# A change to a kernel

A Trainium2 kernel in raw Bass. Each change is traced through the code before it is run; then its result is given, and at the end why.

## The inputs

From the reference program:

~~~python
D_MODEL = 1024
BATCH = 1
SEQ = 1024
DEPTH = 1
CHUNK = 64
GMLP_BLOCK = 128
GMLP_WIDTH = D_MODEL
GMLP_GROUPS = 8
GMLP_GROUP_DIM = GMLP_WIDTH // GMLP_GROUPS
CONV_WIDTH = D_MODEL
CONV_K = 3
PEER_HEADS = 8
PEER_KEY_DIM = 256
PEER_HALF = PEER_KEY_DIM // 2
PEER_N_KEYS = 128
PEER_N_EXPERTS = PEER_N_KEYS * PEER_N_KEYS
PEER_TOPK = 16
PEER_TOKEN_BLOCK = 128
IN_COLS = 2 * GMLP_WIDTH + 3 * CONV_WIDTH + 2 * D_MODEL
DEEPNORM_ALPHA = (2.0 * DEPTH) ** 0.25
DEEPNORM_BETA = (8.0 * DEPTH) ** -0.25
LN_EPS = 1e-5
kernel_name = "hybrid_gmlp_shortconv_peer_deepnorm_adaln"
_drawn_inputs = setup_inputs
def setup_inputs(seed: int = 0) -> dict:
    key = jax.random.key(seed)
    ks = jax.random.split(key, 24)
    nrm = lambda k, shape, s: jax.random.normal(k, shape, jnp.float32) * s
    L, D = DEPTH, D_MODEL
    gate_bias = jnp.concatenate([jnp.zeros((2 * D,)), jnp.ones((D,))] * 2)
    return {
        "x": nrm(ks[0], (BATCH, SEQ, D), 1.0),
        "c": nrm(ks[1], (BATCH, D), 1.0),
        "w_cond": nrm(ks[2], (L, D, 6 * D), 0.5 * D ** -0.5),
        "b_cond": gate_bias[None] + nrm(ks[3], (L, 6 * D), 0.02),
        "w_in": nrm(ks[4], (L, D, IN_COLS), D ** -0.5),
        "gmlp_ln_g": 1.0 + nrm(ks[5], (L, GMLP_WIDTH), 0.05),
        "gmlp_ln_b": nrm(ks[6], (L, GMLP_WIDTH), 0.02),
        "w_spatial": nrm(ks[7], (L, GMLP_GROUPS, GMLP_BLOCK, GMLP_BLOCK), GMLP_BLOCK ** -0.5),
        "b_spatial": 1.0 + nrm(ks[8], (L, GMLP_GROUPS, GMLP_BLOCK), 0.1),
        "conv_w": nrm(ks[9], (L, CONV_K, CONV_WIDTH), CONV_K ** -0.5),
        "p_a": nrm(ks[10], (L, GMLP_WIDTH, D), DEEPNORM_BETA * GMLP_WIDTH ** -0.5),
        "p_b": nrm(ks[11], (L, CONV_WIDTH, D), DEEPNORM_BETA * CONV_WIDTH ** -0.5),
        "w_o": nrm(ks[12], (L, D, D), DEEPNORM_BETA * D ** -0.5),
        "ln1_g": 1.0 + nrm(ks[13], (L, D), 0.05),
        "ln1_b": nrm(ks[14], (L, D), 0.02),
        "w_q_peer": nrm(ks[15], (L, D, PEER_HEADS * PEER_KEY_DIM), D ** -0.5),
        "sub_keys": nrm(ks[16], (L, PEER_HEADS, 2, PEER_N_KEYS, PEER_HALF), PEER_HALF ** -0.5),
        "expert_u": nrm(ks[17], (L, PEER_N_EXPERTS, D), D ** -0.5),
        "expert_v": nrm(ks[18], (L, PEER_N_EXPERTS, D), DEEPNORM_BETA),
        "ln2_g": 1.0 + nrm(ks[19], (L, D), 0.05),
        "ln2_b": nrm(ks[20], (L, D), 0.02),
    }
def setup_inputs(seed=0):
    import zlib
    import numpy as np
    out = dict(_drawn_inputs(seed))
    spreads = {}
    factors = {'gmlp_ln_b': 4.299, 'ln2_b': 2.951}
    for name, (base, spread) in spreads.items():
        noise = np.random.default_rng([zlib.crc32(name.encode()), seed]).standard_normal(out[name].shape)
        drawn = base * np.exp(spread * noise) if base else spread * noise
        out[name] = __import__('jax').numpy.asarray(drawn.astype(out[name].dtype))
    for name, factor in factors.items():
        out[name] = (out[name] * factor).astype(out[name].dtype)
    return out
~~~

## The kernel

This version passes the check below. Parts that the changes do not touch are left out, as marked.

~~~python
from contextlib import ExitStack
import numpy as np
import concourse.bass as bass
from concourse import mybir
ALU = mybir.AluOpType
ACT = mybir.ActivationFunctionType
F32 = mybir.dt.float32
F16 = mybir.dt.float16
U32 = mybir.dt.uint32
I32 = mybir.dt.int32
AX_X = mybir.AxisListType.X
P = 128
D = 1024
S = 1024
KD = D // P
GROUPS = 8
HEADS = 8
NKEYS = 128
TOPK = 16
# ... lines 20 to 29 left out
NBLK = {"A": 3, "B": 5}
FIRST = {"A": 0, "B": 3}
NTOK = {x: NBLK[x] * P for x in "AB"}
NB = S // P
DB = NBLK["B"]
SB = NBLK["A"]
# ... lines 36 to 39 left out
FRONT = {"V": 0, "C": 4, "U": 16, "M": 20, "O": 36, "Q": 40}
COUNT = {"V": 4, "C": 12, "U": 4, "M": 16, "O": 4, "Q": 8}
def _order():
    order = [("A", kind, u) for kind in "VCUMO" for u in range(COUNT[kind])]
    order += [("B", "V", u) for u in range(4)]
    order.append(("B", "C", 0))
    c = 1
    for h in range(HEADS):
        order.append(("A", "Q", h))
        for _ in range(1 + (h % 2) * (h < 6)):
            order.append(("B", "C", c))
            c += 1
    order += [("B", "C", u) for u in range(c, 12)]
# ... lines 53 to 55 left out
    for h in range(2, HEADS):
# ... lines 57 to 66 left out
def _tiles():
    at, first, number = 0, [], []
    for x, kind, u in UNITS:
        if kind == "W":
            k = 0
        elif kind in "VO":
            k = NBLK[x]
# ... lines 74 to 82 left out
FIRST_HEADS = [(h, j, lo, hi) for lo, hi in ((0, 256), (256, 512), (512, 640)) for h in range(2) for j in range(2)]
HEADS_H = {2: (KD, KD + 4), 4: (KD + 4, 2 * KD), 5: (2 * KD, 2 * KD + 4), 6: (2 * KD + 4, 3 * KD)}
def done_tile(n):
    x, kind, u = UNITS[n]
    if (x, kind) == ("B", "O"):
        return T_O + 4 * (DB - 1) + u + 1
# ... lines 89 to 92 left out
    seen, at = [0] * NW, {}
# ... lines 94 to 100 left out
    seen, at = [0] * NW, {}
# ... lines 102 to 110 left out
def split_beside(n):
    late = N_OF["A", "U", 0]
    return [n + NW - 1] if n < late else [n + NW - 1, n + NW] if n == late else [n + NW]
H_AT = {("A", "M", 13): ("HB", 0, 4), ("A", "M", 14): ("HB", 4, 8), ("A", "M", 15): ("HB", 8, 12),
        ("A", "O", 0): ("HB", 12, 16), ("B", "V", 3): ("H2A", 0, 4), ("B", "C", 0): ("H2A", 4, 8)}
# ... lines 116 to 118 left out
X_HA = 0
X_MIX_A = X_HA + KD
X_MOD = X_MIX_A + 2 * SB
X_HB = X_MOD + 1
X_H2A = X_HB + 2 * KD
X_QA = X_H2A + KD
X_MIX_B = X_QA + HEADS * QT["A"]
X_H2B = X_MIX_B + 2 * DB
X_QB = X_H2B + 3 * KD
X_IDX = X_QB + HEADS * QT["B"]
X_G = X_IDX + 6
X_END = X_G + NT // 4
def _h_set(x, first_x, first_h, shift, split):
    return {"x": x, "shift": shift, "x0": first_x, "h0": first_h,
            "tiles": [(k, lo, hi) for lo, hi in split for k in range(KD)]}
H_SET = {"HA": _h_set("A", X_HA, 0, 0, SPLIT["A"]), "HB": _h_set("B", X_HB, KD, 0, SPLIT["B"]),
         "H2A": _h_set("A", X_H2A, 3 * KD, 2, SPLIT["A"]), "H2B": _h_set("B", X_H2B, 4 * KD, 2, SPLIT_H2B)}
N_H = 7 * KD
X_MIX = {"A": X_MIX_A, "B": X_MIX_B}
X_Q = {"A": X_QA, "B": X_QB}
N_SPREAD = NT // 32
E_SPREAD = 2 * NGRP - N_SPREAD - 4
SPREAD_A = {("A", "Q", 1): 0, ("B", "C", 3): 1, ("A", "Q", 3): 2, ("B", "C", 6): 3, ("A", "Q", 5): 4,
# ... lines 142 to 149 stand in the diff
        k["B", "Q", h] = 2 + (h > 1)
    for e in range(2 * NGRP):
        k["B", "E", e] = 2 + e % 2 if e < E_SPREAD - 4 else 2
    groups = NGRP - 2
    left = SLOTS - sum(k.values())
    for g in range(groups):
        k["B", "W", 2 * g] = left * (g + 1) // groups - left * g // groups
    return k
SECTION = _sections()
SEC_UNITS = [u for u in UNITS if u in SECTION]
# ... lines 160 to 166 stand in the diff
    for c in range(len(SEC_UNITS)):
        rows += [("u", s, c) for s in SEC_U[c]] + [("v", s, c) for s in SEC_V[c]]
# ... lines 169 to 180 stand in the diff
    if kind == "E" and u > E_SPREAD + N_SPREAD:
        return "last"
    if kind == "E" and u >= E_SPREAD:
        return "spread"
    if kind == "E":
        return "rank" if u < E_SPREAD - 2 else "gates"
    return "rank" if kind == "Q" and u >= 2 else "own"
def _places():
    last, seen, places, at = {}, {}, [], 0
    for m, (_, _, c) in enumerate(ROWS):
        ring = BUFFERS[_buffers_of(SEC_UNITS[c])]
        r = min(ring, key=lambda i: last.get(i, -1))
        places.append((r, last.get(r), seen.get(r, 0)))
        last[r], seen[r] = m, seen.get(r, 0) + 1
    return places
PLACES = _places()
PHASE = [_buffers_of(SEC_UNITS[c]) for _, _, c in ROWS]
LAST_DOT = max(m for m, row in enumerate(ROWS) if row[0] == "u")
FRONT_ROWS = max(m for m, (r, _, _) in enumerate(PLACES) if 4 <= r < 8) + 1
RANK_ROWS = max(m for m, (r, _, _) in enumerate(PLACES) if r in (8, 9) and PHASE[m] == "rank") + 1
SPREAD_ROWS = max(m for m, (r, _, _) in enumerate(PLACES) if r in (10, 11)) + 1
SHARED = ((1, 0), (4, 0), (2, 1))
OUT_ORDER = [(b, half) for half in range(2) for b in range(DB)]
# ... lines 204 to 207 left out
FINISH += [((b, half), (N_MAIN, N_MAIN + 1)) for b in range(2, DB) for half in range(2)]
# ... lines 209 to 212 left out
def trunk_layer(nc, x, c_row, w_cond, b_col, w_front, ln_g, ln_b, w_spat, b_spat, conv_w,
                ln1_g, ln1_b, keys_t, u_units, v_units, u_rows, v_rows, ln2_g, ln2_b, out):
    with ExitStack() as ctx:
# ... lines 216 to 225 left out
        acc_sp = sb("acc_sp", [P, SB, D])
# ... lines 227 to 231 left out
        iota_jk = sb("iota_jk", [P, TOPK, TOPK], F16)
# ... lines 233 to 248 left out
        weight_sp = sb("weight_sp", [P, SLOTS])
        gate_sp = sb("gate_sp", [P, SLOTS])
        idx_sp = sb("idx_sp", [P, SLOTS], U32)
        def zone(at, n, dt=F32):
# ... lines 253 to 256 left out
        acc_flat = acc_sp[:, :, :].rearrange("p a d -> p (a d)")
# ... lines 258 to 261 left out
        xt = {"A": acc_sp[:, :, :], "B": v3(R1[:, :], DB)}
        x2 = {"A": v3(rows_flat[:, 0:3072], SB), "B": v3(zone(R2, 5120), DB)}
# ... lines 264 to 284 left out
        def rank_views(nb, big, small, keys):
# ... lines 286 to 299 left out
            return {
                "qb": [v3(at["qb0"], 2), v3(at["qb1"], 2)],
                "sc": [bhk(at["sc0"], NKEYS), bhk(at["sc1"], NKEYS)],
                "sc2": bhk(at["sc2"], NKEYS),
                "cand": v3(at["cand"][:, 0:NCAND * nb], nb), "cand2": v3(at["cand"][:, NCAND * nb:2 * NCAND * nb], nb),
                "cmp": at["cmp"][:, 0:128 * nb].bitcast(F16).rearrange("p (b j k) -> p b j k", b=nb, j=TOPK),
# ... lines 306 to 310 left out
                "vals": bhk(at["vals"], TOPK), "idx": bhk(at["idx"].bitcast(U32), TOPK),
# ... lines 312 to 314 left out
                "keys": v3(keys, 2 * HEADS),
            }
        def by_head(ap, nb):
            return ap.rearrange("p (b h k) -> p b h k", b=nb, h=HEADS)
        rk = {"A": rank_views(SB, rows_flat, acc_flat, zone(R3 + 3072, 2048)),
              "B": rank_views(DB, zone(R2, 6400), zone(R2 + 6400, 4880), zone(R2 + 11280, 2048))}
        def by_slot(ap):
            return ap.rearrange("p (h k b) -> p b h k", h=HEADS, b=SB)
        idx_f = idx_sp[:, :].bitcast(F32)
        i1_all = {"A": by_slot(weight_sp[:, :]), "B": by_head(zone(R2 + 13328, 640), DB)}
        i2_all = {"A": by_slot(idx_f), "B": by_head(zone(R2 + 13968, 640), DB)}
        s_all = {"A": by_slot(gate_sp[:, :]), "B": by_head(zone(R2 + 14608, 640), DB)}
# ... lines 327 to 360 left out
        x_in = {"A": sem("xA_in"), "B": sem("xB_in")}
        x2_in = {"A": sem("x2A_in"), "B": sem("x2B_in")}
# ... lines 363 to 368 left out
        bs_in = sem("bs_in")
# ... lines 370 to 373 left out
        x1_stored = {"A": sem("x1A_stored"), "B": sem("x1B_stored")}
# ... lines 375 to 399 left out
        x_free = [sem(f"x_free{i}") for i in range(4)]
# ... lines 401 to 409 left out
        gate_ready = sem("gate_ready")
        slots_ready = sem("slots_ready")
        h2_ready = sem("h2_ready")
        acc_zeroed = sem("acc_zeroed")
# ... lines 414 to 426 left out
        dve_step = sem("dve_step")
# ... lines 428 to 433 left out
        V_LAST = {x: T_OF[N_OF[x, "V", 3]] + NBLK[x] for x in "AB"}
        O_LAST = {"A": T_OF[N_OF["A", "O", 3]] + SB, "B": T_O + 4 * DB}
        M_LAST = {x: done_tile(N_OF[x, "M", 15]) for x in "AB"}
        Q_LAST = {x: done_tile(N_OF[x, "Q", 7]) for x in "AB"}
        E_LAST = done_tile(N_OF["B", "E", 2 * NGRP - 1])
        R_XA, R_VA, R_XB, R_OA, R_HA, R_VB = range(6)
        R_OB = 6
        R_END = R_OB + 2 * DB
        EVA, EVB, EVC = {"A": 0, "B": 10}, {"A": 0, "B": 18}, {"A": 0, "B": 8}
        @block.sync
        def _(sp):
# ... lines 445 to 490 left out
            sp.dma_start(bs_b.rearrange("p g i -> p (g i)"), b_spat.partition_broadcast(P)).then_inc(bs_in, 16)
# ... lines 492 to 499 left out
            sp.wait_ge(x_free[X_MOD % 4], X_MOD // 4 + 1)
            sp.dma_start(mod_dram, modT[0:48, :]).then_inc(mod_stored, 16)
            sp.wait_ge(tile_ready, M_LAST["A"])
# ... lines 503 to 523 left out
            for n in range(n_a + 6, n_o + 4):
                load(n)
                if n == N_OF["B", "U", 0]:
                    sp.wait_ge(mod_stored, 16)
                    sp.dma_start(bs_b.rearrange("p g i -> p (g i)"), b_spat.partition_broadcast(P)).then_inc(bs_in, 16)
                if n == N_OF["B", "M", 8]:
                    sp.wait_ge(norm_ready, 5)
                    sp.wait_ge(x_ready, X_MIX_B + 2 * DB)
# ... lines 532 to 534 left out
            sp.wait_ge(tile_ready, M_LAST["B"])
# ... lines 536 to 538 left out
            for b in range(DB):
# ... lines 540 to 573 left out
            sp.wait_ge(x1_stored["A"], 16)
            sp.wait_ge(x1_stored["B"], 16 * DB)
            sp.wait_ge(row_used, LAST_DOT + 1)
            sp.dma_start(par_end[:, 0, :], mod_row[5 * D:6 * D].partition_broadcast(P)).then_inc(end_in, 16)
            sp.dma_start(par_end[:, 1, :], ln2_g.partition_broadcast(P)).then_inc(end_in, 16)
            sp.dma_start(par_end[:, 2, :], ln2_b.partition_broadcast(P)).then_inc(end_in, 16)
            sp.wait_ge(prod_ready, NGRP)
            for b in range(NB):
                sp.dma_start(x_end[b], x1_dram[b]).then_inc(x_end_in, 16)
            for i, b in enumerate(CLOSE_ORDER):
                sp.wait_ge(y_ready, i + 1)
                sp.dma_start(out[b * P:(b + 1) * P, :], x_end[b]).then_inc(out_stored, 16)
            sp.wait_ge(out_stored, 16 * NB)
        @block.gpsimd
        def _(pool):
            pool.memset(ident[:, :], 0.0).then_inc(zeroed, 1)
            pool.wait_ge(zeroed, 1)
            pool.affine_select(out=ident[:, :], in_=ident[:, :], compare_op=ALU.not_equal, fill=1.0, base=0,
                               pattern=[[-1, P]], channel_multiplier=1).then_inc(ident_ready, 1)
            pool.iota(iota_i[:, :], pattern=[[1, P]], base=0, channel_multiplier=0).then_inc(ident_ready, 1)
            for i in range(2):
                pool.wait_ge(ws_in, 16 * (i + 1))
                pool.memset(ws_t[64:P, :, 0:64], 0.0).then_inc(mask_ready, 1)
# ... lines 597 to 605 stand in the diff
                    if PHASE[m] == "gates":
                        pool.wait_ge(x_ready, X_IDX)
                    if PHASE[m] == "spread":
                        pool.wait_ge(oh_keys_ready, 1)
                    if PHASE[m] == "last":
                        pool.wait_ge(oh_ready, 8 * N_SPREAD)
                    if PHASE[m] == "out":
                        for i in range(4):
                            pool.wait_ge(a_stored[i], 16 * 16)
                if before is not None:
                    pool.wait_ge(row_used, before + 1)
                pool.indirect_dma_start(row_at[r], None, u_rows if table == "u" else v_rows,
                                        bass.IndirectOffsetOnAxis(ap=idx_sp[:, slot:slot + 1], axis=0)
                                        ).then_inc(row_in[r], 16)
        @block.scalar
        def _(act):
            def activation(dst, src, func=ACT.Copy, scale=1.0):
                return nc.scalar.activation(dst, src, func, scale=scale)
            def make_hi(n):
                if n >= len(UNITS) or not CONVERTED[n]:
                    return
                v = V_OF[n]
                act.wait_ge(stage_in[v % 2], 16 * (v // 2 + 1))
# ... lines 629 to 649 left out
            def h_hi_tiles(name, lo, hi):
                h = H_SET[name]
                for i in range(lo, hi):
# ... lines 653 to 660 left out
                    nc.scalar.activation(h_hi[h["x"]][:, k, first * P:last * P], psX[a % 4][:, 0:n], ACT.Identity,
                                         bias=shift, scale=scale).then_inc(x_free[a % 4], 1)
            def gelu_dots(c):
                k = len(SEC_U[c])
                if k:
                    act.wait_ge(row_used, ROW_OF["u", SEC_U[c][-1]] + 1)
                    d = dots[:, c % 8, 0:k]
                    activation(d, d, ACT.Gelu_apprx_tanh).then_inc(gelu_ready, 1)
            def scores(x, h):
                if h >= 2:
                    act.wait_ge(sc_used, (HEADS if x == "B" else 0) + h - 1)
                flat = rk[x]["sc"][h % 2].rearrange("p b h k -> p (b h k)")
                for i in range(QT[x]):
                    a = X_Q[x] + QT[x] * h + i
                    n = min(HT, 256 * NBLK[x] - HT * i)
                    wait_x(act, a)
                    activation(flat[:, HT * i:HT * i + n], psX[a % 4][:, 0:n]).then_inc(x_free[a % 4], 1)
            def spread_keys(x, h):
                k = rk[x]
                act.wait_ge(sc_used, (HEADS if x == "B" else 0) + h + 1)
                for half in range(2):
                    dst = k["keys16"][:, half, :].rearrange("p (b j k) -> p b j k", b=NBLK[x], j=TOPK)
                    activation(dst, k["idx16"][:, :, half, :].unsqueeze(3).to_broadcast([P, NBLK[x], TOPK, TOPK])
                               ).then_inc(keys_spread, 1)
            def indices_out(lo, hi):
                for i in range(lo, hi):
# ... lines 687 to 690 left out
                    if kind < 2:
                        pairs = slice(first * P // 2, last * P // 2)
                        activation(keys_t16[:, pairs, kind, :], psX[a % 4][:, 0:n].rearrange("p (n t) -> p n t", t=2)
                                   ).then_inc(x_free[a % 4], 1)
                    else:
                        activation(g_t[:, at], psX[a % 4][:, 0:n], ACT.Copy, GS).then_inc(x_free[a % 4], 1)
# ... lines 697 to 714 left out
            for n, (x, kind, u) in enumerate(UNITS):
# ... lines 716 to 722 left out
                if kind == "V":
                    for b in range(NBLK[x]):
# ... lines 725 to 729 left out
                elif kind == "C":
# ... lines 731 to 737 left out
                elif kind == "U":
# ... lines 739 to 758 left out
                elif kind == "O":
                    if u == 0:
                        for b in range(DB):
# ... lines 762 to 771 left out
                elif (x, kind) == ("B", "Q") and u < 2:
                    if u == 0:
                        for i, (h, j, lo, hi) in enumerate(FIRST_HEADS):
                            evacuate(T_Q + i, rk["B"]["qb"][h][:, j, lo:hi])
                            if i + 1 in HEADS_H:
                                h_hi_tiles("H2B", *HEADS_H[i + 1])
                            if i in (1, 3):
                                root(R_OB + 2 * (DB - 1) + i // 2, slice(NB - 1, NB))
# ... lines 780 to 784 left out
                elif kind == "E":
                    wait(act, a_stored[u % 4], 16 * (u // 4))
                    if u == 0:
                        act.wait_ge(x1_stored["B"], 16 * DB)
                    slot = v3(a_ring[:, u % 4, :], 2)
                    def spread_out(r):
                        i = u - E_SPREAD
                        for q in range(2):
# ... lines 793 to 795 left out
                            activation(gbuf[i % 2][:, :, 4 * at:4 * at + 4],
                                       psX[a % 4][:, :].rearrange("p (t k) -> p k t", t=4),
                                       ACT.Copy, 1.0 / GS).then_inc(x_free[a % 4], 1)
# ... lines 799 to 808 left out
                if (x, kind, u) == ("A", "C", 5):
# ... lines 810 to 814 left out
                for m in split_beside(n):
                    make_hi(m)
                if (x, kind, u) == ("B", "E", 0):
                    spread_keys("B", 0)
                if (x, kind, u) in SPREAD_A:
                    spread_keys("A", SPREAD_A[x, kind, u])
                if kind == "E" and (u % 5 == 3 and u < 30 or u == 32):
                    spread_keys("B", 1 + u // 5)
                if (x, kind, u) == ("A", "V", 3):
                    root(R_VA, slice(0, SB))
                if (x, kind, u) == ("B", "V", 3):
                    root(R_VB, slice(SB, NB))
                if (x, kind, u) == ("B", "E", E_SPREAD - 2):
                    act.wait_ge(row_used, RANK_ROWS)
                    indices_out(0, 4)
                if kind == "E":
                    if E_SPREAD <= u < E_SPREAD + N_SPREAD:
                        i = u - E_SPREAD
                        for a in range(X_G + 8 * i + 4, X_G + 8 * i + 8):
                            act.wait_ge(x_free[a % 4], a // 4 + 1)
                        act.dma_start(g_dram[:, :, i, :].rearrange("g p n -> p g n"),
                                      gbuf[i % 2].rearrange("p (g j) t -> p g (j t)", g=NGRP // 2)
                                      ).then_inc(g_stored[i % 2], 16)
# ... lines 838 to 844 stand in the diff
                    act.wait_ge(s_shift, 2)
                    activation(s_all["B"], s_all["B"], ACT.Exp).then_inc(s_exp, 1)
                section_gelu(n)
                if (x, kind, u) == ("B", "E", 2 * NGRP - 2):
                    coefficients_hi(0)
            first_w = N_OF["B", "W", 0]
            for g in range(NGRP):
                if g + 1 < NGRP:
                    coefficients_hi(g + 1)
                for half in range(2):
                    n = first_w + 2 * g + half
                    if n + NW < len(UNITS):
                        act.wait_ge(v_ready, OUT_N * g + DB * (half + 1))
                        make_hi(n + NW)
                section_gelu(first_w + 2 * g)
            for i, b in enumerate(CLOSE_ORDER):
                at, y = slice(b, b + 1), y_end[i % 2]
                act.wait_ge(sum_ready, i + 1)
                nc.scalar.activation(y, x_end[b], ACT.Copy, accum_out=total[:, at]).then_inc(act_step, 1)
                act.wait_ge(act_step, 3 * i + 1)
                activation(neg_mean[:, at], total[:, at], ACT.Copy, -1.0 / D).then_inc(act_step, 1)
                act.wait_ge(act_step, 3 * i + 2)
                nc.scalar.activation(y, x_end[b], ACT.Square, bias=neg_mean[:, at], accum_out=squares[:, at]
# ... lines 868 to 872 left out
        def _(dve):
            V = nc.vector
            count = [0]
            def step(ins):
                count[0] += 1
                return ins.then_inc(dve_step, 1)
            def settle():
                dve.wait_ge(dve_step, count[0])
# ... lines 881 to 887 left out
            def split(hi, lo, src, scale, done):
                step(V.tensor_scalar(hi, src, scale, None, ALU.mult))
                settle()
                V.scalar_tensor_tensor(lo, src, scale, hi, ALU.mult, ALU.subtract).then_inc(done, 1)
            def row(ap, blocks):
                return ap.unsqueeze(1).to_broadcast([P, blocks, ap.shape[1]])
            def blk(x):
                return range(FIRST[x], FIRST[x] + NBLK[x])
# ... lines 896 to 901 left out
            def aggregate(blocks, parts):
# ... lines 903 to 906 left out
                V.tensor_scalar(vare[:, at], mv[:, at, 1], EPS, None, ALU.add).then_inc(var_ready, 1)
# ... lines 908 to 921 left out
            def affine(k, dst, blocks, first, g, shift, done):
# ... lines 923 to 928 left out
                for b in blocks:
                    y = dst[:, b - first, :]
                    ins = V.scalar_tensor_tensor(y, y, rstd[:, b:b + 1], shift, ALU.mult, ALU.add)
# ... lines 932 to 935 left out
            def split_h(name, lo, hi):
                h = H_SET[name]
                x = h["x"]
                for i in range(lo, hi):
# ... lines 940 to 942 left out
                    dve.wait_ge(x_free[a % 4], a // 4 + 1)
# ... lines 944 to 955 left out
            def columns(kind, start):
                step(V.tensor_scalar(cols[:, kind, :], modc[:, start:start + KD], AS, None, ALU.mult))
                settle()
                V.tensor_scalar(cols[:, kind + 1, :], modc[:, start + KD:start + 2 * KD], 1.0, AS, ALU.add, ALU.mult
                                ).then_inc(cols_ready, 1)
            def u_row(slot, j, c):
                r, _, uses = PLACES[ROW_OF["u", slot]]
# ... lines 963 to 965 left out
            def v_row(slot):
                r, _, uses = PLACES[ROW_OF["v", slot]]
                dve.wait_ge(row_in[r], 16 * (uses + 1))
                if slot >= SB:
                    dve.wait_ge(row_used, ROW_OF["v", slot - SB] + 1)
                dst = acc_sp[:, slot % SB, :]
                V.scalar_tensor_tensor(dst, row_at[r], weight_sp[:, slot:slot + 1], dst,
                                       ALU.mult, ALU.add).then_inc(row_used, 1)
            weighed = [0]
            def weigh(c):
                at = SEC_U[c]
                if c < 0 or not at:
                    return
                weighed[0] += 1
                dve.wait_ge(gelu_ready, weighed[0])
                at = slice(at[0], at[-1] + 1)
                V.scalar_tensor_tensor(weight_sp[:, at], dots[:, c % 8, 0:at.stop - at.start], WS * AS,
                                       gate_sp[:, at], ALU.mult, ALU.mult).then_inc(weight_ready, 1)
            def section(unit):
                if unit not in SEC_OF:
                    return
                c = SEC_OF[unit]
                for j, slot in enumerate(SEC_U[c]):
                    u_row(slot, j, c)
                    yield
# ... lines 991 to 997 stand in the diff
                    yield
                if c >= 3:
                    weigh(c - 3)
            def rows_of(unit):
                for _ in section(unit):
                    pass
            dve.wait_ge(ident_ready, 2)
            step(V.tensor_copy(iota_jk[:, :, :], iota_i[:, 0:TOPK].unsqueeze(2).to_broadcast([P, TOPK, TOPK])))
            step(V.memset(modc[:, :], 0.0))
            step(V.memset(end_eps[:, :], EPS))
            dve.wait_ge(tanh_c, 1)
            step(V.scalar_tensor_tensor(c_bc, c_th, 1.0, c_bc, ALU.add, ALU.mult))
            settle()
            cond_dots(0)
            cond_dots(1)
            dve.wait_ge(x_in["A"], 16)
            statistics(xt["A"], blk("A"), 0)
            cond_dots(2)
            normalise(R_XA, xt["A"], xt["A"], blk("A"), 0, norm_ready)
            for i in range(3, 8):
                cond_dots(i)
            dve.wait_ge(small_in, 32)
            dve.wait_ge(cond_used, 8)
            settle()
            step(V.tensor_tensor(modc[:, 0:16], modc[:, 0:16], bcol[:, 0:16], ALU.add))
# ... lines 1023 to 1037 left out
            def after_v(x, k, blocks):
# ... lines 1039 to 1041 left out
                affine(None, xt[x], blocks, FIRST[x], par[:, 0, :], par[:, 1, :],
                       norm_ready if blocks[-1] == FIRST[x] + NBLK[x] - 1 else None)
            def conv_unit(x, n, u):
# ... lines 1045 to 1047 left out
                if u % 3 == 1:
                    dve.wait_ge(tile_free, T_OF[n] + NT_OF[n])
                    if x == "B":
                        step(V.tensor_copy(e[:, :, 0:2], carry[:, 2 * q:2 * q + 2, :]))
                    V.tensor_tensor(evAd[x], evAd[x], evB[x], ALU.mult).then_inc(evB_free, 1)
                    dve.wait_ge(evB_free, EVB[x] + 2 * q + 1)
                    settle()
                    if x == "A":
                        step(V.tensor_copy(carry[:, 2 * q:2 * q + 2, :], e[:, :, tok:tok + 2]))
                    for j in range(2):
                        step(V.tensor_scalar(evC[x][:, j, :], e[:, j, 0:tok], cw[:, 2 * q + j, 0:1], None, ALU.mult))
                    settle()
                    for tap in (1, 2):
                        for j in range(2):
                            ins = V.scalar_tensor_tensor(evC[x][:, j, :], e[:, j, tap:tap + tok], cw[:, 2 * q + j, tap:tap + 1],
                                                         evC[x][:, j, :], ALU.mult, ALU.add)
                            if (tap, j) == (2, 1):
                                ins.then_inc(evA_free, 1)
                            else:
                                step(ins)
                        settle()
                if u % 3 == 2:
                    dve.wait_ge(tile_free, T_OF[n] + NT_OF[n])
                    dve.wait_ge(evA_free, 1 + EVA[x] + q + 1)
# ... lines 1072 to 1079 stand in the diff
                    ins = V.tensor_tensor(mixb[x][:, g:g + 4, b * P:(b + 1) * P],
# ... lines 1081 to 1089 stand in the diff
                step(V.tensor_tensor(ev, ev, mixb[x][:, 2 * u:2 * u + 2, :], ALU.mult))
                settle()
                hi, lo = (y[:, 2 * u:2 * u + 2, :] for y in ya[x])
                step(V.tensor_scalar(hi, ev, AS, None, ALU.mult))
                settle()
                V.scalar_tensor_tensor(lo, ev, AS, hi, ALU.mult, ALU.subtract).then_inc((evA_free, evB_free)[u % 2], 1)
            def merge_unit(x, n, u):
                q = u // 4
                if u % 2 == 0:
                    return
                dve.wait_ge(tile_free, T_OF[n] + NT_OF[n])
                if u % 4 == 1:
                    V.scalar_tensor_tensor(evAd[x], evB[x], 1.0, evAd[x], ALU.add, ALU.mult).then_inc(evB_free, 1)
                    return
                V.scalar_tensor_tensor(evC[x], evB[x], 1.0, evC[x], ALU.add, ALU.mult).then_inc(evB_free, 1)
                dve.wait_ge(evB_free, EVB[x] + 10 + 2 * q + 2)
                V.tensor_tensor(evAd[x], evAd[x], evC[x], ALU.add).then_inc(evC_free, 1)
                dve.wait_ge(evC_free, EVC[x] + 5 + q)
                hi, lo = (y[:, 2 * q:2 * q + 2, :] for y in mg[x])
                step(V.tensor_scalar(hi, evAd[x], 0.5 * AS, None, ALU.mult))
                settle()
                V.scalar_tensor_tensor(lo, evAd[x], 0.5 * AS, hi, ALU.mult, ALU.subtract).then_inc(evA_free, 1)
            def o_unit_A(n, u):
# ... lines 1113 to 1120 left out
                step(V.scalar_tensor_tensor(y, x2["A"][:, :, at], ALPHA, y, ALU.mult, ALU.add))
# ... lines 1122 to 1125 left out
            def after_o_A():
# ... lines 1127 to 1132 left out
                step(V.tensor_scalar(par[:, 1, :], par[:, 1, :], 1.0, None, ALU.add))
                settle()
                step(V.tensor_tensor(h2_sp[:, :, :], x2["A"], row(par[:, 1, :], SB), ALU.mult))
                settle()
                V.tensor_tensor(h2_sp[:, :, :], h2_sp[:, :, :], row(par[:, 0, :], SB), ALU.add).then_inc(h2_ready, 1)
            def o_block_B(b):
# ... lines 1139 to 1146 left out
                step(V.scalar_tensor_tensor(y, xb, ALPHA, y, ALU.mult, ALU.add))
                settle()
                statistics(xt["B"], blocks, SB)
                if b == DB - 1:
# ... lines 1151 to 1154 left out
                if b == DB - 1:
# ... lines 1156 to 1178 left out
            def rank(x, h):
                k, nb = rk[x], NBLK[x]
                vals, idx, sel, tops, cand, cmp_t = (k[i] for i in ("vals", "idx", "sel", "tops", "cand", "cmp"))
                done = (HEADS if x == "B" else 0) + h + 1
                for i in range(QT[x]):
                    a = X_Q[x] + QT[x] * h + i
                    dve.wait_ge(x_free[a % 4], a // 4 + 1)
# ... lines 1186 to 1191 left out
                for first, rows_, columns in ((0, slice(0, 4), slice(0, TOPK)), (64, slice(4, TOPK), slice(0, 4))):
                    n, m = rows_.stop - rows_.start, columns.stop
                    dst = cand[:, :, first:first + n * m].rearrange("p b (i j) -> p b i j", i=n)
                    step(V.tensor_tensor(dst, vals[:, :, 0, rows_].unsqueeze(3).to_broadcast([P, nb, n, m]),
                                         vals[:, :, 1, columns].unsqueeze(2).to_broadcast([P, nb, n, m]), ALU.add))
# ... lines 1197 to 1213 left out
                step(V.scalar_tensor_tensor(k["at_f"], k["sel_bf"], -12.0, k["sel_af"], ALU.add, ALU.max))
                settle()
                step(V.tensor_scalar(k["off_f"], k["at_f"], 4.0, 48.0, ALU.mult, ALU.add))
# ... lines 1217 to 1223 left out
                for half, dst in ((0, i1_all[x]), (1, i2_all[x])):
                    yield
                    place = k["place16"][half].rearrange("p (b k) -> p b k", b=nb)
                    step(V.tensor_tensor(cmp_t, place.unsqueeze(2).to_broadcast([P, nb, TOPK, TOPK]),
                                         iota_jk[:, :, :].unsqueeze(1).to_broadcast([P, nb, TOPK, TOPK]), ALU.is_equal))
                    settle()
                    if (x, h) == ("A", HEADS - 1):
                        keys = k["idx16"][:, :, half, :].unsqueeze(3).to_broadcast([P, nb, TOPK, TOPK])
                    else:
                        dve.wait_ge(keys_spread, 2 * (done - (x == "B")) - 1 + half)
                        keys = k["keys16"][:, half, :].rearrange("p (b j k) -> p b j k", b=nb, j=TOPK)
                    step(V.tensor_tensor(cmp_t, cmp_t, keys, ALU.mult))
                    settle()
                    for n in (8, 4, 2):
                        step(V.tensor_tensor(cmp_t[:, :, 0:n, :], cmp_t[:, :, 0:n, :], cmp_t[:, :, n:2 * n, :], ALU.add))
                        settle()
                    step(V.tensor_tensor(slot(dst), cmp_t[:, :, 0, :], cmp_t[:, :, 1, :], ALU.add))
                    settle()
            def shift_scores(x):
                s4 = s_all[x]
                most = rk[x]["rsum"].rearrange("p (b h) -> p b h", h=HEADS)
                step(V.tensor_copy(most, s4[:, :, :, 0]))
                settle()
                V.tensor_tensor(s4, s4, most.unsqueeze(3).to_broadcast([P, NBLK[x], HEADS, TOPK]), ALU.subtract
                                ).then_inc(s_shift, 1)
            def gates(x, done):
                s4 = s_all[x]
                total, inv = (rk[x][i].rearrange("p (b h) -> p b h", h=HEADS) for i in ("rsum", "rinv"))
                dve.wait_ge(s_exp, done)
                step(V.tensor_reduce(total, s4, AX_X, ALU.add))
                settle()
                step(V.reciprocal(rk[x]["rinv"], rk[x]["rsum"]))
                settle()
# ... lines 1257 to 1266 stand in the diff
                    ranks[x, h] = rank(x, h)
                for _ in range(pieces):
                    next(ranks[x, h], None)
            def idx_t():
                for i in range(4):
                    a = X_IDX + 5 - i
                    dve.wait_ge(x_free[a % 4], a // 4 + 1)
                by_pair = g_t.rearrange("p (n t) -> p n t", t=2)
                step(V.tensor_copy(gates16[:, :, 0, :], by_pair))
                settle()
                step(V.tensor_tensor(gates16[:, :, 1, :], by_pair, gates16[:, :, 0, :], ALU.subtract))
                step(V.tensor_copy(iota_k2, iota_i[:, :].unsqueeze(2).to_broadcast([P, P, 2])))
                settle()
            def onehot_keys(q):
                if q >= 4:
                    dve.wait_ge(x_ready, X_G + q - 3)
                at = keys_t16[:, 2 * q:2 * q + 2, :, :].rearrange("p n c t -> p (n c) t").unsqueeze(2).to_broadcast([P, 4, P, 2])
                V.tensor_tensor(oh_keys[:, q % 4].rearrange("p n c k t -> p (n c) k t"),
                                iota_k2.unsqueeze(1).to_broadcast([P, 4, P, 2]), at, ALU.is_equal).then_inc(oh_keys_ready, 1)
            def onehot_gate(q):
                dve.wait_ge(oh_keys_ready, q + 1)
                at = gates16[:, 2 * q:2 * q + 2, :, :].unsqueeze(3).to_broadcast([P, 2, 2, P, 2])
                both = oh_keys[:, q % 4, :, 1:2, :, :].to_broadcast([P, 2, 2, P, 2])
# ... lines 1290 to 1304 left out
            def spreads(unit):
                return unit[1] == "E" and unit[2] >= E_SPREAD - 1
            n_pairs = 24
            pair = 8
            for n, unit in enumerate(UNITS):
                x, kind, u = unit
                if kind == "W":
                    break
                if x == "A" and kind != "Q" and n % 2 == 0 and n >= 2 and pair < n_pairs:
                    cond_dots(pair)
                    pair += 1
                    if pair == n_pairs:
                        dve.wait_ge(cond_used, n_pairs)
                        settle()
                        V.tensor_tensor(modc[:, 16:48], modc[:, 16:48], bcol[:, 16:48], ALU.add).then_inc(mod_ready, 1)
                        dve.wait_ge(mod_ready, 1)
                        columns(2, 3 * KD)
                if unit == ("A", "M", 13):
                    wait_x(dve, X_MOD)
                    V.tensor_copy(modT, psX[X_MOD % 4][:, 0:P]).then_inc(x_free[X_MOD % 4], 1)
                if unit in H_AT:
                    split_h(*H_AT[unit])
                if x == "B" and kind == "C" and 1 <= u <= DB:
                    after_v("B", R_VB, range(SB + u - 1, SB + u))
                if kind == "V":
                    v_statistics(x, n, u)
                    if (x, u) == ("A", 3):
                        after_v("A", R_VA, blk("A"))
                elif kind == "C":
                    if (x, u) == ("A", 4):
                        dve.wait_ge(x_in["B"], 16)
# ... lines 1336 to 1342 stand in the diff
                    merge_unit(x, n, u)
                elif (x, kind) == ("A", "O"):
                    o_unit_A(n, u)
                    if u == 3:
                        after_o_A()
                elif (x, kind) == ("B", "O"):
                    if u == 0:
                        for b in range(DB):
                            if b == 3:
                                split_h("H2B", 0, KD)
                            o_block_B(b)
                        split_h("H2B", 2 * KD, 3 * KD)
                if not spreads(unit):
                    for m in split_beside(n):
                        make_lo(m)
                if (x, kind) == ("B", "O"):
                    continue
                if x == "B" and kind == "C" and u:
                    h = max(i for i in range(HEADS) if N_OF["A", "Q", i] < n)
# ... lines 1362 to 1376 stand in the diff
                    rank_some("B", 0, 9)
                elif kind == "E" and u < E_SPREAD - 4:
                    h = min(1 + (u - 1) // 5, 7)
                    rank_some("B", h, 2 if u % 5 == 1 or u >= 33 else 1)
                if (x, kind, u) == ("B", "U", 1):
                    dve.wait_ge(h2_ready, 1)
                if kind == "E" and u == E_SPREAD - 5:
                    rank_some("B", 7, 9)
                    shift_scores("B")
                if kind == "E" and u == E_SPREAD - 3:
                    gates("B", 2)
                if kind == "E" and u >= E_SPREAD + N_SPREAD:
                    if u == 2 * NGRP - 2:
                        product(0)
                    make_lo(n + NW - 1)
                    if u == 2 * NGRP - 1:
                        dve.wait_ge(row_used, SPREAD_ROWS)
                        coefficients_lo(0)
                    rows_of(unit)
                elif kind == "E" and u >= E_SPREAD:
                    rest = section(unit)
                    for q in range(8 * (u - E_SPREAD), 8 * (u - E_SPREAD) + 8):
                        onehot_keys(q)
# ... lines 1400 to 1406 left out
                else:
                    rows_of(unit)
# ... lines 1409 to 1411 left out
            def shared_out(g, i):
# ... lines 1413 to 1417 left out
                else:
                    V.tensor_tensor(dst, ps_shared[:, :], dst, ALU.add).then_inc(v_free, 1)
# ... lines 1420 to 1443 left out
            def close_sum(i, b):
                y = y_end[i % 2]
                if b < SB:
                    step(V.scalar_tensor_tensor(y, acc_sp[:, b, :], DESCALE, par_end[:, 0, :], ALU.mult, ALU.mult))
# ... lines 1448 to 1461 left out
                V.scalar_tensor_tensor(x_end[b], x_end[b], ALPHA, y, ALU.mult, ALU.add).then_inc(sum_ready, 1)
            def close(i, b):
                inverse(R_END + i, range(b, b + 1))
                step(V.scalar_tensor_tensor(x_end[b], x_end[b], neg_mean[:, b:b + 1], par_end[:, 1, :], ALU.add, ALU.mult))
                settle()
                V.scalar_tensor_tensor(x_end[b], x_end[b], rstd[:, b:b + 1], par_end[:, 2, :],
                                       ALU.mult, ALU.add).then_inc(y_ready, 1)
# ... lines 1469 to 1477 left out
        def _(pe):
            mm = nc.tensor.matmul
            def x_tile(a):
                wait(pe, x_free[a % 4], a // 4)
# ... lines 1482 to 1512 left out
            def feature_unit(n, hl, between=None):
# ... lines 1514 to 1518 left out
                for j in range(2):
                    for i, (lo, hi) in enumerate(parts):
                        wait(pe, tile_free, t - 3)
                        product(psU[t % 4][:, 0:hi - lo],
                                [lambda k, s=s: wu[s][:, k, j * P:(j + 1) * P] for s in range(2)],
                                [lambda k, s=s: hl[s][:, k, lo:hi] for s in range(2)],
# ... lines 1525 to 1532 left out
            def transposes(name, lo, hi):
                h = H_SET[name]
                src = (xt if h["shift"] == 0 else x2)[h["x"]]
                for i in range(lo, hi):
# ... lines 1537 to 1542 left out
            def mix(x, lo, hi):
                for i in range(lo, hi):
                    b, g = i // 2, 4 * (i % 2)
                    ps = x_tile(X_MIX[x] + i)
# ... lines 1547 to 1572 left out
            def first_heads(n):
                for i, (h, j, lo, hi) in enumerate(FIRST_HEADS):
                    if i in HEADS_H:
                        pe.wait_ge(norm_ready, 5 + (4 if i < 5 else DB))
# ... lines 1577 to 1579 left out
                    if lo == 0 and j == 0:
# ... lines 1581 to 1583 left out
                    product(psU[(T_Q + i) % 4][:, 0:hi - lo],
                            [lambda k, s=s: wu[s][:, k, j * P:(j + 1) * P] for s in range(2)],
                            [lambda k, s=s: (h_hi, h_lo)[s]["B"][:, k, lo:hi] for s in range(2)], range(KD)
                            ).then_inc(tile_ready, 1)
            def q_scores(x, n, h):
                pe.wait_ge(tile_free, T_Q + 12 if (x, h) in (("B", 0), ("B", 1)) else T_OF[n] + NT_OF[n])
                pe.wait_ge(keys_in, 16 * (1 + (x == "B")))
                qb, keys = rk[x]["qb"][h % 2], rk[x]["keys"]
                pairs = [(b, half) for b in range(NBLK[x]) for half in range(2)]
# ... lines 1593 to 1598 left out
            def index_tiles(lo, hi):
                for i in range(lo, hi):
# ... lines 1601 to 1609 left out
            for n, (x, kind, u) in enumerate(UNITS):
# ... lines 1611 to 1617 left out
                if (x, kind, u) in H_AT:
                    name, lo, hi = H_AT[x, kind, u]
                    pe.wait_ge(norm_ready, 3 if name == "HB" else 4)
                    transposes(name, lo, hi)
# ... lines 1622 to 1625 left out
                if kind == "U" and u == 0:
# ... lines 1627 to 1638 left out
                elif (x, kind) == ("B", "O"):
                    if u == 0:
                        for b in range(DB):
                            if b == 0:
                                o_first(x, [(n + c, T_O + c, 0) for c in range(4)])
                                continue
# ... lines 1645 to 1656 left out
                elif kind == "U" and u < 2:
                    feature_unit(n, hl, mix_between(x, u))
                elif kind in "VO":
                    wait_w(n)
                    for b in range(NBLK[x]):
                        token_tile(n, T_OF[n] + b, b, hl if kind == "V" else mg[x])
# ... lines 1663 to 1676 left out
                elif (x, kind, u) == ("B", "E", E_SPREAD - 1):
                    def gates_between(r, s):
                        if (r, s) == (1, 2):
                            pe.wait_ge(gate_ready, 2)
# ... lines 1681 to 1692 left out
            for i in range(4):
                a = X_END - 1 - i
                pe.wait_ge(x_free[a % 4], a // 4 + 1)
# ... lines 1696 to 1724 left out
def kernel(**inputs):
# ... lines 1726 to 1738 left out
    arrays = {
# ... lines 1740 to 1751 left out
        "keys_t": a["sub_keys"][0].reshape(2 * HEADS, NKEYS, P).transpose(2, 0, 1),
# ... lines 1753 to 1766 left out
~~~

## The check

Each version is built for the chip and then run in the instruction-level simulator with its race detector on. The run must end, and the outputs must be finite and agree with the reference within bounds. A version can fail by a data race, a semaphore race, a deadlock, NaN or inf, wrong values, a read of memory that it has not written, or a refusal by the build. The simulator fills memory that was never written with NaN and refuses most reads of bytes that still belong to an earlier tile.

## Change 1, to the kernel above

~~~diff
--- before.py
+++ after.py
@@ -142,8 +142,11 @@
             ("B", "C", 9): 5, ("A", "Q", 7): 6}
 SLOTS = SB * HEADS * TOPK
 LAG = 32
+FIRST_ROWS = 5
+FIRST_SLOTS = SB * (HEADS - 1) * TOPK
 def _sections():
-    k = {("B", "U", u): 0 for u in (1, 2, 3)}
+    k = {("B", "C", 11): 0}
+    k.update({("B", "U", u): 0 for u in (1, 2, 3)})
     for u in range(16):
         k["B", "M", u] = (3 + u % 2) * (u > 0)
     for h in range(HEADS):
@@ -160,7 +163,7 @@
 SEC_OF = {u: c for c, u in enumerate(SEC_UNITS)}
 _AT = [sum(SECTION[u] for u in SEC_UNITS[:c]) for c in range(len(SEC_UNITS) + 1)]
 SEC_V = [range(_AT[c], _AT[c + 1]) for c in range(len(SEC_UNITS))]
-_DOTTED = [0, LAG // 4, LAG // 2, 3 * LAG // 4] + [min(SLOTS, at + LAG) for at in _AT[4:]]
+_DOTTED = [0, FIRST_ROWS, 12, 19, 26] + [min(SLOTS, at + LAG) for at in _AT[5:]]
 SEC_U = [range(_DOTTED[c], _DOTTED[c + 1]) for c in range(len(SEC_UNITS))]
 def _rows():
     rows = []
@@ -169,12 +172,12 @@
     return rows
 ROWS = _rows()
 ROW_OF = {row[:2]: m for m, row in enumerate(ROWS)}
-BUFFERS = {"front": [0, 1, 2, 3, 4, 5, 6, 7], "own": [0, 1, 2, 3], "rank": [0, 1, 2, 3, 8, 9, 17],
+BUFFERS = {"front": [4, 5, 6, 7, 3, 0, 1, 2], "own": [0, 1, 2, 3], "rank": [0, 1, 2, 3, 8, 9, 17],
            "gates": [0, 1, 2, 3, 10], "spread": [0, 1, 2, 3, 10, 11], "last": [0, 1, 2, 3, 8, 9],
            "out": [0, 1, 2, 3, 12, 13, 14, 15, 16]}
 def _buffers_of(unit):
     _, kind, u = unit
-    if kind in "UM":
+    if kind in "CUM":
         return "front"
     if kind == "W":
         return "out"
@@ -597,9 +600,13 @@
             pool.wait_ge(mask_ready, 2)
             pool.wait_ge(slots_ready, 1)
             pool.wait_ge(h2_ready, 1)
-            pool.memset(acc_sp[:, :, :], 0.0).then_inc(acc_zeroed, 1)
             for m, (table, slot, _) in enumerate(ROWS):
                 r, before, _ = PLACES[m]
+                if m == FIRST_ROWS:
+                    pool.wait_ge(slots_ready, 2)
+                if m == ROW_OF["u", SEC_U[4][0]]:
+                    pool.wait_ge(gate_ready, 1)
+                    pool.memset(acc_sp[:, :, :], 0.0).then_inc(acc_zeroed, 1)
                 if m and PHASE[m] != PHASE[m - 1]:
                     if PHASE[m] == "rank":
                         pool.wait_ge(norm_ready, 5 + DB)
@@ -838,7 +845,7 @@
                     act.wait_ge(tile_free, t + 4)
                     act.dma_start(a_dram[u // 2, :, 2 * (u % 2):2 * (u % 2) + 2, :], v3(a_ring[:, u % 4, :], 2)
                                   ).then_inc(a_stored[u % 4], 16)
-                if (x, kind, u) == ("B", "U", 0):
+                if (x, kind, u) == ("B", "U", 1):
                     act.wait_ge(s_shift, 1)
                     activation(gate_sp[:, :], gate_sp[:, :], ACT.Exp).then_inc(s_exp, 1)
                 if (x, kind, u) == ("B", "E", E_SPREAD - 4):
@@ -991,7 +998,7 @@
                 if SEC_V[c]:
                     assert c >= 4 and SEC_V[c][-1] < SEC_U[c - 3].start
                     dve.wait_ge(weight_ready, weighed[0])
-                    if c < 6:
+                    if c < 7:
                         dve.wait_ge(acc_zeroed, 1)
                 for slot in SEC_V[c]:
                     v_row(slot)
@@ -1072,8 +1079,8 @@
                     V.tensor_tensor(evC[x], evC[x], evB[x], ALU.mult).then_inc(evB_free, 1)
                     dve.wait_ge(evB_free, EVB[x] + 2 * q + 2)
                     split(yb[x][0][:, 2 * q:2 * q + 2, :], yb[x][1][:, 2 * q:2 * q + 2, :], evC[x], AS, evC_free)
-            def mix_out(x):
-                for i in range(2 * NBLK[x]):
+            def mix_out(x, lo, hi):
+                for i in range(lo, hi):
                     a = X_MIX[x] + i
                     b, g = i // 2, 4 * (i % 2)
                     wait_x(dve, a)
@@ -1081,9 +1088,9 @@
                                           psX[a % 4][:, :].rearrange("p (g i) -> p g i", g=4),
                                           bs_b[:, g:g + 4, :], ALU.add)
                     ins.then_inc(x_free[a % 4], 1)
-                for i in range(4):
-                    a = X_MIX[x] + 2 * NBLK[x] - 1 - i
-                    dve.wait_ge(x_free[a % 4], a // 4 + 1)
+                if hi == 2 * NBLK[x]:
+                    for a in range(X_MIX[x] + hi - 4, X_MIX[x] + hi):
+                        dve.wait_ge(x_free[a % 4], a // 4 + 1)
             def u_unit(x, n, u):
                 dve.wait_ge(tile_free, T_OF[n] + NT_OF[n])
                 ev = (evAd, evB)[u % 2][x]
@@ -1257,10 +1264,11 @@
                 V.tensor_tensor(s4, s4, inv.unsqueeze(3).to_broadcast([P, NBLK[x], HEADS, TOPK]), ALU.mult
                                 ).then_inc(gate_ready, 1)
                 dve.wait_ge(gate_ready, done)
-            def slots_A():
-                step(V.scalar_tensor_tensor(idx_f, weight_sp[:, :], float(NKEYS), idx_f, ALU.mult, ALU.add))
-                settle()
-                V.tensor_copy(idx_sp[:, :], idx_f).then_inc(slots_ready, 1)
+            def slots_A(lo, hi):
+                at = idx_f[:, lo:hi]
+                step(V.scalar_tensor_tensor(at, weight_sp[:, lo:hi], float(NKEYS), at, ALU.mult, ALU.add))
+                settle()
+                V.tensor_copy(idx_sp[:, lo:hi], at).then_inc(slots_ready, 1)
             ranks = {}
             def rank_some(x, h, pieces):
                 if (x, h) not in ranks:
@@ -1336,7 +1344,12 @@
                         statistics(xt["B"], blk("B"), SB)
                     if (x, u) == ("A", 6):
                         normalise(R_XB, xt["B"], xt["B"], blk("B"), SB, norm_ready)
+                    if (x, u) == ("B", 11):
+                        slots_A(0, FIRST_SLOTS)
                     conv_unit(x, n, u)
+                    if (x, u) == ("B", 11):
+                        dve.wait_ge(bs_in, 32)
+                        mix_out("B", 0, 4)
                 elif kind == "U":
                     u_unit(x, n, u)
                 elif kind == "M":
@@ -1362,15 +1375,19 @@
                     rank_some("A", h, 3 if h % 2 == 0 else 2)
                 if (x, kind) == ("A", "Q") and u:
                     rank_some("A", u - 1, 9)
-                if (x, kind, u) in (("A", "C", 11), ("B", "C", 11)):
-                    dve.wait_ge(bs_in, 16 * (1 + (x == "B")))
-                    mix_out(x)
+                if (x, kind, u) == ("A", "C", 11):
+                    dve.wait_ge(bs_in, 16)
+                    mix_out("A", 0, 2 * SB)
                 if (x, kind, u) == ("B", "C", 11):
+                    rows_of(unit)
+                    mix_out("B", 4, 8)
                     rank_some("A", 7, 9)
+                    slots_A(FIRST_SLOTS, SLOTS)
+                    mix_out("B", 8, 2 * DB)
                     shift_scores("A")
-                if (x, kind, u) == ("B", "U", 0):
+                    continue
+                if (x, kind, u) == ("B", "U", 1):
                     gates("A", 1)
-                    slots_A()
                 if (x, kind, u) == ("B", "Q", 1):
                     rank_some("B", 0, 3)
                 if kind == "E" and u == 0:
~~~

### Trace

1. Hunks in order.
 - `_sections` adds `("B","C",11)` with 0 v rows and constants `FIRST_ROWS = 5`, `FIRST_SLOTS = 3*7*16 = 336`.
 - `_DOTTED` becomes `[0, 5, 12, 19, 26]` plus `_AT[5:] + 32`.
 - The front ring becomes `[4,5,6,7,3,0,1,2]`, and kind C maps to it.
 - Pool: the memset of `acc_sp` moves into the row loop, behind `gate_ready`; `slots_ready` 2 gates row 5.
 - ACT: the A `Exp` on `gate_sp` moves from U0 to U1.
 - DVE: `acc_zeroed` is waited for `c < 7`; `mix_out` takes a range; `slots_A` takes a range; unit C11 is reordered and ends in `continue`; `gates("A", 1)` moves to U1.

2. Section numbers. Units: c=0 C11, 1 U1, 2 U2, 3 U3, 4 M0, 5 M1. `_AT[0..5]` are all 0, so `_DOTTED[5]` = 32. `SEC_U` is 0–4, 5–11, 12–18, 19–25, 26–31, then 32–35 for M1 (3+1=4 rows). The list has 5 + (len−5) entries, so lengths agree. Does `assert c >= 4 and SEC_V[c][-1] < SEC_U[c - 3].start` hold? c=5: 3 < 12. c=6: v rows 4–6, 6 < 19. c=7: v rows 7–10, 10 < 26. c=8: M4, v rows 11–13, 13 < 32. It holds; the lag is then constant.

3. Weights. `weigh(c - 3)` at the end of section 3 (U3) weighs slots 0–4, and section 4 weighs 5–11. M1 needs weights 0–3, which are done. `gate_sp` must be final by U3: `gates("A", 1)` runs at U1 and waits `gate_ready`. That closes. `weighed` counts only non-empty sections, as `gelu_dots` does.

4. Row ring. `min` over equal −1 takes list order: rows 0–4 take 4,5,6,7,3 and rows 5–7 take 0,1,2; row 8 reuses 4 with `before` = 0. `FRONT_ROWS`, `RANK_ROWS` and `PLACES` are computed, so they follow. The DVE consumes rows in `ROWS` order, so `row_used` = m+1 still names row m.

5. Pool order. Row 0 waits `slots_ready` 1 and `h2_ready`. Row 5 waits `slots_ready` 2, which the DVE raises in C11 after `rows_of(unit)` has consumed rows 0–4; no cycle. Row 26 (`SEC_U[4][0]` = 26, no v rows earlier, so m=26) waits `gate_ready` 1, raised at U1 before U1's own rows. Rows 5–25 cover U1–U3. No cycle either.

6. The accumulator. `acc_flat` holds the small rank views of A, including `rsum` and `rinv`. Is the memset after the last use? `gate_ready` is raised by the multiply that reads `inv`, the last instruction of `gates`, and rank A 7 is earlier on the DVE with a `settle` at its end. First `v_row` is in c=5; c=5 and c=6 both wait `acc_zeroed`, which covers all three blocks.

7. Indices. `slots_A(0, 336)` needs heads 0–6 complete. Head 6 gets three pieces in C10 and nine at `("A","Q",7)`, as before. `by_slot` is `(h k b)`, so head 7 occupies slots 336–383 and its later writes touch other bytes of `weight_sp` and `idx_sp`. The in-place step is settled before `tensor_copy`; the gather reads `idx_sp` after `slots_ready`. The second call covers 336–383 after `rank_some("A", 7, 9)`. Closed.

8. `h2_sp` read in C11. The DVE's `dve.wait_ge(h2_ready, 1)` stands at U1, after the first dot rows. Is the read unordered with the write in `after_o_A`? The Vector page of the Trainium skill says that a same-engine read directly after a write can be stale without a semaphore. `u_row`'s wait lines are left out; `v_row` waits `row_in[r]`, and consuming a gathered row demands the same. The gather was issued after Pool waited `h2_ready`, so the order passes through Pool. This closes on that wait.

9. `mix_out`. Calls cover 0–3, 4–7, 8–9: all ten tiles once, in X order. The last call waits tiles 6–9, one per bank, so every earlier increment is covered before U0 reads `mixb`. For A, `hi` = 6 gives tiles 2–5, the same set as before. `bs_in` 32 is waited before the first B read.

10. Can `mix_out("B", 0, 4)` stall? It now precedes `make_lo` of C11 and the five dot rows. The PE makes these tiles in U0. After `N_OF["A","U",0]`, `split_beside(n)` is `n + NW`, and U0's low half was made earlier, for A's U0. ACT could hang only if `section_gelu` at C11 waited for the rows of C11 itself while the PE needs ACT to empty U0 tiles; that body is left out. `weigh` trails by three sections, so a lagging gelu is the likely form, but nothing printed settles it.

11. `continue`. It skips the final `else: rows_of(unit)`, and C11 calls `rows_of` itself, so the section runs once. Skipped branches name U, Q and E only. `make_lo` has run before it.

12. Exp at U1. ACT waits `s_shift` 1, raised in C11; DVE at U1 runs `u_unit`, then waits `s_exp` 1. ACT reaches the Exp after U1's evacuations and before `section_gelu(n)`. No cycle.

13. Buffers used early. Rows 0–4 may land as soon as C11 starts on the DVE, while `rank_some("A", 7, 2)` runs before `rows_of`. A's big rank area is `rows_flat`. If buffer 3 is `rows_flat[3072:4096]`, it may hold a view of A. Head 7 uses `qb[1]`, `sc[1]` and `sc2`; `qb[0]` and `sc[0]` are dead, since head 6 is ranked. So the gather is harmless if that view is one of the last two and a race if it is `sc2`, `sc1` or `qb1`. The layout is left out. The choice of 3 alone, with 0–2 held to `slots_ready` 2, fits a dead view there or none.

14. Buffers 4–7. Their places are left out as well; if they cover the h tiles or keys of A, the last reader would be the PE at A Q 7, and `slots_ready` 1 shows only that head 6 is ranked. This stays open.

15. Weighing. All printed arithmetic, semaphores and lifetimes close. The riskiest new access is the gather of rows 0–4 during rank A 7, held only by `pool.wait_ge(slots_ready, 1)`; a failure there would be a data race. A stall in step 10 ranks behind it. The split of the ring into five early buffers and three late ones fits the printed waits, so the forecast leans to a pass with real doubt.

Verdict before the run: it passes the check (chance of passing: 60 in 100).

### Result

The version passed the check. It also gave the right result on a Trainium2 chip.

## Why change 1 passed

A near version failed with a data race:

~~~text
RaceCondition: Single-core race (core 0)
WRITE(acc_sp) without proper synchronization with prior op WRITE(acc_sp) which is Pool instruction #16, but this WRITE is only synchronized with Pool instructions through #10.
Prior Instruction I-993 :  PL Memset wait:S[slots_ready]>=2 out=[dt.float32@acc_sp_set:[[3072, 128], [1, 3072]]] mode=Const constant=0  update:S[acc_zeroed]++1
Current Instruction I-8787 : DVE TensorCopy wait:S[x_free0]>=17 out=[dt.float32@acc_sp_set+2784:[[3072, 128], [1, 24]]] in=[dt.float32@gate_sp_set:[[384, 128], [1, 3], [48, 8]]]  update:S[dve_step]++1
~~~

From that version to this one:

~~~diff
--- before.py
+++ after.py
@@ -605,4 +605,6 @@
                 if m == FIRST_ROWS:
                     pool.wait_ge(slots_ready, 2)
+                if m == ROW_OF["u", SEC_U[4][0]]:
+                    pool.wait_ge(gate_ready, 1)
                     pool.memset(acc_sp[:, :, :], 0.0).then_inc(acc_zeroed, 1)
                 if m and PHASE[m] != PHASE[m - 1]:
~~~

The riskiest place is `pool.memset(acc_sp[:, :, :], 0.0)`. A's small rank views lie on `acc_flat`, the same bytes, and the memset now stands inside the row loop, so it must come after their last use. `pool.wait_ge(gate_ready, 1)` keeps that order. `gate_ready` is raised by the multiply that ends `gates("A", 1)`; that multiply reads `inv`, and `shift_scores("A")` is earlier on the DVE.

The near version lacked that wait and put the memset at row 5, behind `slots_ready` 2. The second `slots_A` call raises that value, and `shift_scores("A")` follows it. Its message names the Pool memset waiting `S[slots_ready]>=2` and a DVE TensorCopy of 24 elements from `gate_sp` into `acc_sp`. This is `step(V.tensor_copy(most, s4[:, :, :, 0]))`: 3 blocks × 8 heads = 24. The message says that the copy is synchronized with Pool only through #10, while the memset is #16. Nothing ordered the two writes.

The deciding rule, that two engines' writes of one memory need synchronization, comes from the message. The Trainium skill agrees that engines are unsynchronized. Later accumulation is held by `dve.wait_ge(acc_zeroed, 1)` under `c < 7`. The near version was not run on a chip.

The trace in hindsight. Step 6 decided it: `gate_ready` follows the last use of A's small views. It took the place of `rsum` from a layout left out; the message confirms it, with the 24-element copy in `acc_sp`. Step 6 does not mention the `rsum` write in `shift_scores`, which the same semaphore covers.

At least one step is false in its words. Step 15 says "held only by `pool.wait_ge(slots_ready, 1)`"; Pool also waits `h2_ready` 1 before row 0, as step 5 had it. Its "riskiest new access" was also not the place where the near version broke.

The section, tile and row counts recompute as written. Steps 10, 13 and 14 rest on left-out lines. The pass settles their doubts for the simulator, and the chip gave the right result.

To carry over. When a memset of reused memory moves, list every later access through the old views, including small statistics written after the signal it waits for, and check that its semaphore is raised after the last one.
